# A change to a kernel

A Trainium2 kernel in raw Bass. Each change is traced through the code before it is run; then its result is given, and at the end why.

## The inputs

From the reference program:

~~~python
D_MODEL = 1024
BATCH = 1
SEQ = 512
DEPTH = 1
HEAD_DIM = 64
ROPE_DIM = HEAD_DIM // 4
ROPE_THETA = 500000.0
NORM_EPS = 1e-6
D_FF = 2816
NSA_HEADS = 8
NSA_KV_GROUPS = 2
NSA_HPG = NSA_HEADS // NSA_KV_GROUPS
CMP_BLOCK = 32
CMP_STRIDE = 16
CMP_HIDDEN = 2 * HEAD_DIM
SLC_BLOCK = 64
SLC_TOPN = 16
WIN = 512
Q_BLOCK = 128
FORCE = 1e9
DIL_PAIRS = ((128, 1), (512, 4), (2048, 16))
DIL_GROUPS = len(DIL_PAIRS)
DIL_HEADS = 4
DIL_BLOCK = 128
NSA_Q = NSA_HEADS * HEAD_DIM
NSA_KV = NSA_KV_GROUPS * HEAD_DIM
DIL_W = DIL_HEADS * HEAD_DIM
IN_SIZES = (NSA_Q, 6 * NSA_KV, 3 * NSA_HEADS, 3 * DIL_GROUPS * DIL_W, 2 * D_MODEL)
N_IN = sum(IN_SIZES)
NEG = -1e30
kernel_name = "hybrid_nsa_dilated_macaron_block"
_drawn_inputs = setup_inputs
def setup_inputs(seed: int = 0) -> dict:
    key = jax.random.key(seed)
    ks = jax.random.split(key, 20)
    f32 = jnp.float32
    def w(k, shape, fan_in):
        return jax.random.normal(k, shape, f32) * fan_in ** -0.5
    def gain(k, shape):
        return 1.0 + 0.02 * jax.random.normal(k, shape, f32)
    x = jax.random.normal(ks[0], (BATCH, SEQ, D_MODEL), f32)
    offset = jax.random.randint(ks[1], (BATCH, 1), 0, 4096, dtype=jnp.int32)
    positions = (offset + jnp.arange(SEQ, dtype=jnp.int32)[None, :]).astype(jnp.int32)
    return {
        "x": x,
        "positions": positions,
        "norm_ffn1": gain(ks[2], (DEPTH, D_MODEL)),
        "ffn1_w_in": w(ks[3], (DEPTH, D_MODEL, 2 * D_FF), D_MODEL),
        "ffn1_w_out": w(ks[4], (DEPTH, D_FF, D_MODEL), D_FF),
        "norm_mix": gain(ks[5], (DEPTH, D_MODEL)),
        "w_in": w(ks[6], (DEPTH, D_MODEL, N_IN), D_MODEL),
        "cmp_pos": 0.02 * jax.random.normal(ks[7], (DEPTH, 2, CMP_BLOCK, HEAD_DIM), f32),
        "cmp_w1": w(ks[8], (DEPTH, 2, CMP_BLOCK * HEAD_DIM, CMP_HIDDEN), CMP_BLOCK * HEAD_DIM),
        "cmp_w2": w(ks[9], (DEPTH, 2, CMP_HIDDEN, HEAD_DIM), CMP_HIDDEN),
        "w_branch_nsa": w(ks[10], (DEPTH, NSA_Q, D_MODEL), NSA_Q),
        "w_branch_dil": w(ks[11], (DEPTH, DIL_W, D_MODEL), DIL_W),
        "w_out": w(ks[12], (DEPTH, D_MODEL, D_MODEL), D_MODEL),
        "norm_ffn2": gain(ks[13], (DEPTH, D_MODEL)),
        "ffn2_w_in": w(ks[14], (DEPTH, D_MODEL, 2 * D_FF), D_MODEL),
        "ffn2_w_out": w(ks[15], (DEPTH, D_FF, D_MODEL), D_FF),
        "norm_final": gain(ks[16], (D_MODEL,)),
    }
def setup_inputs(seed=0):
    import zlib
    import numpy as np
    out = dict(_drawn_inputs(seed))
    spreads = {}
    factors = {'norm_ffn1': 6.455,
     'norm_mix': 8.0,
     'cmp_pos': 37.616,
     'norm_ffn2': 18.692,
     'norm_final': 8.163}
    for name, (base, spread) in spreads.items():
        noise = np.random.default_rng([zlib.crc32(name.encode()), seed]).standard_normal(out[name].shape)
        drawn = base * np.exp(spread * noise) if base else spread * noise
        out[name] = __import__('jax').numpy.asarray(drawn.astype(out[name].dtype))
    for name, factor in factors.items():
        out[name] = (out[name] * factor).astype(out[name].dtype)
    return out
~~~

## The kernel

This version passes the check below. Parts that the changes do not touch are left out, as marked.

~~~python
from contextlib import ExitStack
import numpy as np
import concourse.bass as bass
from concourse import mybir
ALU = mybir.AluOpType
ACT = mybir.ActivationFunctionType
AX = mybir.AxisListType
F32 = mybir.dt.float32
F32R = mybir.dt.float32r
BF16 = mybir.dt.bfloat16
I32 = mybir.dt.int32
P = 128
T = 512
D = 1024
FF = 2816
TT = T // P
KD = D // P
FT = FF // P
HALF = FT // 2
DH = 64
# ... lines 21 to 36 left out
SLOT = 16 * P
NG = 24
VCOL = 2 * P + NG
# ... lines 40 to 61 left out
def build(nc, x, positions, norm_ffn1, ffn1_w_in, ffn1_w_out, norm_mix, w_in, cmp_pos, cmp_w1, cmp_w2,
# ... lines 63 to 65 left out
    with outer:
        def sem(name):
            return outer.enter_context(nc.semaphore(name))
        def sb(name, shape, dt=F32, scope=outer):
            return scope.enter_context(nc.sbuf_tensor(name, shape, dt))
        xT = sb("xT", [P, KD, T])
        const = sb("const", [P, 2 * P + 4])
        vec_rows = sb("vec_rows", [64, P])
        norm_s = sb("norm_s", [P, 4, TT])
        rstd_col = sb("rstd_col", [P, TT])
        warm = sb("warm", [P, 1])
# ... lines 77 to 79 left out
        w_raw = sb("w_raw", [P, 2, KD * VCOL])
        w_hi = sb("w_hi", [P, 2, KD * VCOL], F32R)
        w_lo = sb("w_lo", [P, 2, KD * VCOL], F32R)
# ... lines 83 to 86 left out
        square = sb("square", [P, 2, T])
        tmp_a = sb("tmp_a", [P, T])
        tmp_b = sb("tmp_b", [P, T])
# ... lines 90 to 93 left out
        ident = const[:, 0:P]
        ones = const[:, P:2 * P]
        freq = const[:, 2 * P:2 * P + 1]
        with ExitStack() as scope:
            x_nat = sb("x_nat", [P, TT, D], F32, scope)
# ... lines 99 to 123 left out
        cmp_w1_tiles = [probs[:, :, :].rearrange("p a c -> p (a c)").rearrange("p (j h) -> p j h", h=P),
                        v_dil[:, :, :, :].rearrange("p a b c -> p (a b c)")[:, 0:SLOT].rearrange("p (j h) -> p j h", h=P)]
# ... lines 126 to 130 left out
        ps = outer.enter_context(nc.psum_tensor("ps", [P, 8, T], F32))
        def ktiles(w):
            return w.rearrange("(k p) c -> p k c", p=P)
        win = ktiles(w_in[0])
        MU = []
        def columns(cols, c):
            MU.append((c * len(cols) * KD, [((i * KD * c, KD, c), win[:, :, at:at + c])
                                            for i, at in enumerate(cols)], True))
# ... lines 139 to 146 left out
        for u in range(2):
            MU.append((SLOT, [((i * KD * P, KD, P), wq[:, :, g, (2 * u + i) * DH:(2 * u + i + 1) * DH], 0, g * DH)
# ... lines 149 to 151 left out
        def heads_swapped(cols):
            MU.append((SLOT, [((i * KD * P, KD, P), win[:, :, at + (DH - to):at + (DH - to) + DH], 0, to)
                              for i, at in enumerate(cols) for to in (0, DH)], True))
            return len(MU) - 1
        U_QK = [[(heads_swapped if g else lambda cols: columns(cols, P))(
            [DCOL + g * 256 + hp * P, DCOL + DW + g * 256 + hp * P]) for g in range(3)] for hp in range(2)]
        nsa_w = w_branch_nsa[0].rearrange("(g h d) c -> g d h c", g=2, d=DH)
        dil_w = ktiles(w_branch_dil[0])
        U_GM, U_BR = {}, {}
        def gate_unit(m):
            if m < KD:
                U_GM[m] = columns([MCOL + m * P, MCOL + D + m * P], P)
        gate_unit(0)
        gate_unit(1)
        for mm in range(KD // 2):
            gate_unit(2 * mm + 2)
            cs = slice(mm * 256, mm * 256 + 256)
            MU.append((6 * 256, [((0, 4, 256), nsa_w[0][:, :, cs], 0), ((0, 4, 256), nsa_w[1][:, :, cs], DH),
                                 ((1024, 2, 256), dil_w[:, :, cs])], True))
            U_BR[mm] = len(MU) - 1
            gate_unit(2 * mm + 3)
        wo = ktiles(w_out[0])
        U_WO = []
        for mm in range(KD // 2):
            cs = slice(mm * 256, mm * 256 + 256)
            MU.append((SLOT, [((h * 1024, 4, 256), wo[:, 4 * h:4 * h + 4, cs]) for h in range(2)], True))
# ... lines 178 to 181 left out
        N_UNITS = FFN2 + FU
        landed_at = []
        total = [0, 0]
        for j in range(N_UNITS):
            n = len(MU[j - MIX0][1]) if MIX0 <= j < FFN2 else 2
            total[j % 2] += 16 * n
            landed_at.append(total[j % 2])
# ... lines 189 to 194 stand in the diff
        vec_landed = sem("gains_and_cmp_pos_landed")
        x_landed = [sem(f"x_features_landed_{h}") for h in range(2)]
        gains_psum = sem("gains_in_psum")
        gains_ready = sem("gains_ready")
        pos_landed = sem("positions_landed")
        small_landed = sem("mixer_constants_landed")
        tokens_landed = sem("shifted_tokens_landed")
        out_landed = sem("out_landed")
        xt_psum = sem("x_transposed_in_psum")
        x_new = sem("residual_ready")
        g_hi = sem("xg_hi_ready")
        g_lo = sem("xg_lo_ready")
        sq_ready = sem("square_ready")
        acc_done = sem("square_added")
# ... lines 209 to 217 left out
        ffn_sems = [{n: sem(f"ffn{i}_{n}") for n in
# ... lines 219 to 276 left out
        CH = [("t", U_CTOK, 0, "tok0"), ("t", U_CTOK, 1, "tok1"), ("t", U_K, 0, "ks"), ("t", U_K, 1, "kw")]
# ... lines 278 to 295 left out
        def final_view(tt):
            return w_raw[:, tt // 2, (tt % 2) * D:(tt % 2) * D + D]
# ... lines 298 to 316 left out
        def width_of(j):
            if MIX0 <= j < FFN2:
                return MU[j - MIX0][0]
            return SLOT if j - (FFN2 if j >= FFN2 else 0) < FT else HALF * P
# ... lines 321 to 335 left out
        N_QKV = sum(c < N_CH3 for c, _, _ in PIECES)
# ... lines 337 to 350 left out
        def fill_of(c):
            return [n for n, (cc, _) in FILL.items() if cc == c]
# ... lines 353 to 367 left out
        def gate_args(m):
            return (tmp_a[:, :], tmp_b[:, :]) if m % 2 == 0 else (square[:, 0, :], square[:, 1, :])
        block = outer.enter_context(nc.Block())
        def load(sp, j, s, pieces):
            for piece in pieces:
# ... lines 373 to 375 left out
                dst = w_raw[p0:p0 + rows, s, at:at + k * c].rearrange("p (k c) -> p k c", k=k)
                if len(piece) > 3:
                    dst = dst[:, :, piece[3]:piece[3] + src.shape[2]]
                sp.dma_start(dst, src).then_inc(landed[s], 16)
        def sync_ffn(sp, base, wi, wd, before=None):
            wi, wd = ktiles(wi[0]), ktiles(wd[0])
            k0 = base
            def up(i, s, wait):
                f = 2 * i + s
                if wait:
# ... lines 386 to 394 stand in the diff
                    up(i, s, True)
            with sp.Fori(0, KD) as m:
                for s in range(2):
                    sp.wait_ge(lo_ready, k0 + FT + 2 * m + s - 1)
                    load(sp, None, (base + s) % 2,
                         [((0, 6, P), wd[:, s * HALF:s * HALF + 6, bass.ds(m * P, P)]),
                          ((6 * P, 5, P), wd[:, s * HALF + 6:(s + 1) * HALF, bass.ds(m * P, P)])])
# ... lines 402 to 412 stand in the diff
                load(sp, j, j % 2, pieces)
                if u == U_Q[0]:
                    sp.wait_ge(proj_read, 2)
                    for kv in range(2):
                        for par in range(2):
                            for g in range(2):
                                sp.dma_start(pool[par * DH:par * DH + DH, 12 + 2 * kv + g, 0:T - par],
                                             pool[g * DH:g * DH + DH, 10 + kv, par:T]).then_inc(tokens_landed, 16)
            sync_ffn(sp, FFN2, ffn2_w_in, ffn2_w_out)
            ov = out[0].rearrange("(t p) d -> p t d", p=P)
            for tt in range(TT):
                sp.wait_ge(fin_act, tt + 1)
                sp.wait_ge(fin_dve, tt + 1)
                sp.dma_start(ov[:, tt, :], final_view(tt)).then_inc(out_landed, 16)
            sp.wait_ge(out_landed, 16 * TT)
        def pool_squares(pe, n):
            for m in range(KD if n < 3 else KD - 1):
                v = KD * n + m
                pe.wait_ge(sq_ready, v + 1)
                if m == 0:
                    if n:
                        pe.wait_ge(col_psum, n)
                    nc.gpsimd.tensor_copy(sumsq[:, :], square[:, m % 2, :]).then_inc(acc_done, 1)
                else:
                    pe.wait_ge(acc_done, v)
                    nc.gpsimd.tensor_tensor(sumsq[:, :], sumsq[:, :], square[:, m % 2, :], ALU.add).then_inc(acc_done, 1)
        def pool_rope(pl, c):
            r = ROPED.index(c)
            x = pool[:, slot_of[CH[c][3]], :]
            pl.wait_ge(proj_read, c + 1)
            if r:
                pl.wait_ge(rope_done, r)
            for at in (0, DH):
                for i, j in ((0, 8), (8, 0)):
                    pl.dma_start(tmp_a[at + i:at + i + 8, :], x[at + j:at + j + 8, :]).then_inc(swap_landed, 16)
            nc.gpsimd.tensor_tensor(tmp_b[:, :], x, cos_t[:, :], ALU.mult).then_inc(cos_ready, 1)
            pl.wait_ge(swap_landed, 64 * (r + 1))
            nc.gpsimd.tensor_tensor(tmp_a[:, :], tmp_a[:, :], sin_t[:, :], ALU.mult).then_inc(sin_ready, 1)
            pl.wait_ge(cos_ready, r + 1)
            pl.wait_ge(sin_ready, r + 1)
            out_, a, b = pool[:, roped_slot[CH[c][3]], :], tmp_a[:, :], tmp_b[:, :]
# ... lines 454 to 456 left out
            nc.gpsimd.tensor_tensor(out_, a, b, ALU.add).then_inc(rope_done, 1)
        def pool_values_by_class(pl, c):
            _, _, tt, name = CH[c]
            pl.wait_ge(proj_read, c + 1)
            n = P // CLS
            for r in range(CLS):
                pl.dma_start(v_dil[tt * n:tt * n + n, r, int(name[2]), :],
# ... lines 464 to 469 stand in the diff
            pl.wait_ge(ffn_sems[0]["unit_done"], FU)
            pl.dma_start(mask[:, :], masks).then_inc(small_landed, 16)
            for kv, dst in enumerate(cmp_w1_tiles):
                pl.dma_start(dst, cmp_w1[0, kv].rearrange("(j q) h -> q j h", q=P)).then_inc(w1_landed, 16)
            pl.dma_start(w2[:, :, :], cmp_w2[0].rearrange("v h d -> h v d")).then_inc(small_landed, 16)
            nc.gpsimd.memset(k_cmp[:, :], 0.0)
            nc.gpsimd.memset(probs_t[:, :, :], 0.0).then_inc(padded, 1)
            for c in range(len(CH)):
                if c in ROPED:
                    pool_rope(pl, c)
                elif by_class(CH[c][3]):
                    pool_values_by_class(pl, c)
            pool_squares(pl, 2)
            pool_squares(pl, 3)
        def act_split(act, j, it=0):
            s, k = j % 2, j
            if j >= N_UNITS:
                return
            act.wait_ge(landed[s], landed_at[j] + 32 * it)
            if k >= 2:
                done, value = release(before_in_slot(j))
# ... lines 491 to 504 stand in the diff
            if KD * n + m0 >= 2:
                act.wait_ge(acc_done, v - 1)
            if n < 3:
                nc.scalar.activation(tile_of(xg_hi, m), tile_of(xT, m), ACT.Copy,
                                     scale=gains[:, n, bass.ds(m, 1)]).then_inc(g_hi, 1)
            nc.scalar.activation(square[:, m0 % 2, :], tile_of(xT, m), ACT.Square).then_inc(sq_ready, 1)
            if n == 3:
                nc.scalar.activation(tile_of(xT, m), tile_of(xT, m), ACT.Copy,
# ... lines 513 to 516 left out
        def act_ffn(act, i, base, norm):
            S = ffn_sems[i]
            def evac(f):
# ... lines 520 to 522 left out
                nc.scalar.activation(tile_of(p_hi, f), tmp_b[:, :], ACT.Copy).then_inc(S["prod_hi"], 1)
            act_std(act, norm)
            act_split(act, base + 2)
            act_split(act, base + 3)
            evac(0)
            evac(1)
            with act.Fori(1, FT // 2 - 1) as it:
                for s in range(2):
                    act_split(act, base + s + 2, it)
                    evac(2 * it + s)
            for s in range(2):
                act_split(act, base + FT + s)
# ... lines 535 to 539 left out
            with act.Fori(0, KD // 2 - 1) as it:
                for ml in range(2):
                    act_split(act, base + FT + 2 * ml + 2, 2 * it)
                    act_split(act, base + FT + 2 * ml + 3, 2 * it)
                    act_gain(act, norm + 1, ml, 2 * it)
            for ml in range(2):
                for h in range(2):
                    act_split(act, base + FU - 2 + 2 * ml + h)
                act_gain(act, norm + 1, KD - 2 + ml)
                if ml == 0:
                    nc.scalar.activation(warm[:, :], ones[:, 0:1], ACT.Sqrt)
# ... lines 551 to 565 left out
        def act_copy_probs(act, n):
# ... lines 567 to 570 left out
            if it[0] == "cmp":
                nc.scalar.activation(probs_t[0:NC, e, 0:T], ps[0:NC, 4, :], ACT.Copy).then_inc(pt_act, 1)
            else:
                nk = (it[3] + 1) * P if it[0] == "nsa" else T
                nc.scalar.activation(probs_t[:, e, 0:nk], ps[:, 4, 0:nk], ACT.Copy).then_inc(pt_act, 1)
        def act_y(act, n):
# ... lines 577 to 580 left out
            nc.scalar.activation(dst, src, ACT.Copy).then_inc(y_read, 1)
# ... lines 582 to 587 left out
        def act_split_y(act, c):
            act.wait_ge(y_read, c + 1)
            act.wait_ge(scores_psum, N_NSA + 8)
            nc.scalar.activation(y_parts[c][0][:, :], y[:, c, :], ACT.Copy).then_inc(y_hi_ready, 1)
        def act_attend(act, a, b):
            act_exp(act, a)
            act_exp(act, a + 1)
            for n in range(a, b):
# ... lines 596 to 599 left out
                    act_y(act, n - 1)
                c = filled(n - 1)
                if c is not None and ends_unit(c):
                    act_split(act, MIX0 + CH[c][1] + 2)
                if splits_y(n) is not None:
                    act_split_y(act, splits_y(n))
            act_y(act, b - 1)
            act_split_y(act, 5)
# ... lines 608 to 627 stand in the diff
                    act_split(act, MIX0 + 2)
                elif step[0] == "chunk":
                    if step[-1] != (0, KD // 2) and ends_unit(step[1]):
                        act_split(act, MIX0 + CH[step[1]][1] + 2)
                elif step[0] == "rstd":
                    act_std(act, 1)
                elif step[0] == "gates":
# ... lines 635 to 647 left out
            for m in range(KD):
                if m % 2 == 0 and m + 2 < KD:
                    act_split(act, MIX0 + U_GM[m + 2] + 2)
                act.wait_ge(merged_ready, m + 1)
                nc.scalar.activation(merged[m][0][:, :], gate_args(m)[0], ACT.Copy).then_inc(m_hi, 1)
                if m % 2:
                    act_split(act, MIX0 + U_BR[m // 2] + 2)
                if m + 2 < KD:
                    act_sigmoid(act, m + 2)
                    if m % 2:
                        act_split(act, MIX0 + U_GM[m + 2] + 2)
            for m in range(KD):
                act_gain(act, 2, m)
                if m % 2:
                    act_split(act, MIX0 + U_WO[m // 2] + 2)
            act_ffn(act, 1, FFN2, 2)
            for tt in range(TT):
# ... lines 665 to 668 left out
                nc.scalar.activation(final_view(tt)[:, 0:T], ps[:, 2 * tt, :], ACT.Copy,
# ... lines 670 to 675 left out
        V = nc.vector
        def dve_split(dve, j, it=0, half=None):
            s, k = j % 2, j
            if j >= N_UNITS:
                return
            w = width_of(j)
            c = slice(0, w) if half is None else slice(half * w // 2, (half + 1) * w // 2)
            dve.wait_ge(hi_ready, k + 1 + 2 * it)
# ... lines 684 to 689 stand in the diff
                dve.wait_ge(g_hi, v + 1)
                V.scalar_tensor_tensor(out=tile_of(xg_lo, m), in0=tile_of(xT, m), scalar=gains[:, n, bass.ds(m, 1)],
                                       in1=tile_of(xg_hi, m).bitcast(F32), op0=ALU.mult,
                                       op1=ALU.subtract).then_inc(g_lo, 1)
        def dve_rstd(dve, n):
            var, std, inv, t = (norm_s[:, i, :] for i in range(4))
            dve.wait_ge(col_psum, n + 1)
            V.tensor_scalar(var, ps[:, 7, 0:2 * TT].rearrange("p (t two) -> p t two", two=2)[:, :, 0],
                            1.0 / D, EPS, ALU.mult, ALU.add).then_inc(var_ready, 1)
# ... lines 699 to 707 left out
            for tt in range(TT):
                last = V.tensor_scalar(tmp_a[:, tt * P:tt * P + P], ident, rstd_col[:, tt:tt + 1], None, ALU.mult)
# ... lines 710 to 714 left out
        def dve_ffn(dve, i, base, norm):
            S = ffn_sems[i]
            def evac(f, s):
                dve.wait_ge(S["unit_done"], f + 1)
                V.tensor_tensor(tmp_a[:, :], ps[:, 2 * s, :], rstd_row[:, :], ALU.mult).then_inc(S["gate_scaled"], 1)
                if not (isinstance(f, int) and f == 0):
                    dve.wait_ge(S["prod_lo"], f)
                V.tensor_tensor(tmp_b[:, :], ps[:, 2 * s + 1, :], rstd_row[:, :], ALU.mult).then_inc(S["value_scaled"], 1)
                dve.wait_ge(S["silu_ready"], f + 1)
                dve.wait_ge(S["value_scaled"], f + 1)
                V.tensor_tensor(tmp_b[:, :], tmp_a[:, :], tmp_b[:, :], ALU.mult).then_inc(S["prod_ready"], 1)
                dve.wait_ge(S["prod_hi"], f + 1)
                V.tensor_tensor(tile_of(p_lo, f), tmp_b[:, :], tile_of(p_hi, f).bitcast(F32),
                                ALU.subtract).then_inc(S["prod_lo"], 1)
            def residual(m0, it=0):
                v = KD * (norm + 1) + m0 + it
                dve.wait_ge(S["unit_done"], FT + 2 * (m0 + it + 1))
                V.scalar_tensor_tensor(out=tile_of(xT, m0 + it), in0=ps[:, 4 + m0 % 2, :], scalar=0.5,
                                       in1=tile_of(xT, m0 + it), op0=ALU.mult, op1=ALU.add).then_inc(x_new, 1)
                dve_gain(dve, norm + 1, m0, it)
            dve_rstd(dve, norm)
            dve_split(dve, base + 2)
            dve_row(dve, norm)
            evac(0, 0)
            dve_split(dve, base + 3)
# ... lines 740 to 742 left out
            with dve.Fori(1, FT // 2 - 1) as it:
                for s in range(2):
                    dve_split(dve, base + s + 2, it)
                    evac(2 * it + s, s)
            for s in range(2):
                dve_split(dve, base + FT + s)
# ... lines 749 to 751 left out
            with dve.Fori(0, KD // 2 - 1) as it:
                for ml in range(2):
                    dve_split(dve, base + FT + 2 * ml + 2, 2 * it)
                    dve_split(dve, base + FT + 2 * ml + 3, 2 * it)
                    residual(ml, 2 * it)
            for ml in range(2):
                for h in range(2):
                    dve_split(dve, base + FU - 2 + 2 * ml + h)
                residual(KD - 2 + ml)
        def dve_rope_tables(dve, part):
# ... lines 762 to 766 left out
            elif part == 1:
                turns = tmp_a[:, :]
                link(dve, V.tensor_scalar(turns, angle, float(1 / (2 * np.pi)), MAGIC, ALU.mult, ALU.add))
                link(dve, V.tensor_scalar(turns, turns, MAGIC, None, ALU.subtract))
# ... lines 771 to 784 left out
        def dve_chunk(dve, c):
            kind, _, i, name = CH[c]
# ... lines 787 to 816 left out
        def dve_prepare(dve, n):
            it, e, b = ITEMS[n], n % 2, 2 * (n % 2)
            dve.wait_ge(scores_psum, n + 1)
            if it[0] == "cmp":
# ... lines 821 to 826 left out
                V.tensor_tensor(probs[:, e, 0:2 * P].rearrange("p (g q n) -> p g q n", g=2, q=TT), sc,
                                top.unsqueeze(3).broadcast_to([P, 2, TT, NC]), ALU.subtract).then_inc(bias_ready, 1)
# ... lines 829 to 840 left out
        def dve_factor(dve, n):
            it, e = ITEMS[n], n % 2
            dve.wait_ge(exp_ready, n + 1)
            if it[0] == "cmp":
                v = probs[:, e, 0:2 * P].rearrange("p (g q n) -> p g q n", g=2, q=TT)
                total, factor = (stat[:, e, j, :].rearrange("p (g q) -> p g q", g=2) for j in (2, 3))
                link(dve, V.tensor_reduce(total, v, AX.X, ALU.add))
                link(dve, V.tensor_scalar(stat[:, e, 2, :], stat[:, e, 2, :], 0.5, None, ALU.max))
                link(dve, V.reciprocal(stat[:, e, 0, :], stat[:, e, 2, :]))
                inv = stat[:, e, 0, :].rearrange("p (g q) -> p g q", g=2)
                V.tensor_tensor(factor, inv, head_gates(it[1], 0), ALU.mult).then_inc(factor_ready, 1)
                dve.wait_ge(factor_ready, n + 1)
                V.tensor_tensor(v, v, factor.unsqueeze(3).broadcast_to([P, 2, TT, NC]), ALU.mult).then_inc(scaled_ready, 1)
            elif it[0] == "nsa":
                _, hh, i, qt = it
                link(dve, V.reciprocal(stat[:, e, 0, 0:2], stat[:, e, 2, 0:2]))
                V.tensor_tensor(stat[:, e, 3, 0:2], stat[:, e, 0, 0:2], head_gates(hh, 1 + i)[:, :, qt],
                                ALU.mult).then_inc(factor_ready, 1)
                dve.wait_ge(factor_ready, n + 1)
                nk = (qt + 1) * P
                V.tensor_scalar(probs[:, e, 0:nk], probs[:, e, 0:nk], stat[:, e, 3, 0:1], None, ALU.mult)
                V.tensor_scalar(probs[:, e, T:T + nk], probs[:, e, T:T + nk], stat[:, e, 3, 1:2], None,
                                ALU.mult).then_inc(scaled_ready, 1)
            else:
                link(dve, V.tensor_tensor(stat[:, e, 2, 3:4], stat[:, e, 2, 0:1], stat[:, e, 2, 1:2], ALU.add))
                V.reciprocal(stat[:, e, 3, 0:1], stat[:, e, 2, 3:4]).then_inc(factor_ready, 1)
                dve.wait_ge(factor_ready, n + 1)
                v = probs[:, e, 0:T + 2 * P]
                V.tensor_scalar(v, v, stat[:, e, 3, 0:1], None, ALU.mult).then_inc(scaled_ready, 1)
# ... lines 870 to 879 left out
        def dve_split_y(dve, c):
            dve.wait_ge(y_hi_ready, c + 1)
            V.tensor_tensor(y_parts[c][1][:, :], y[:, c, :], y_parts[c][0][:, :].bitcast(F32),
                            ALU.subtract).then_inc(y_lo_ready, 1)
        def dve_attend(dve, a, b):
            dve_prepare(dve, a)
            dve_prepare(dve, a + 1)
# ... lines 887 to 897 stand in the diff
                if c is not None and ends_unit(c):
                    dve_split(dve, MIX0 + CH[c][1] + 2, half=0)
                c = filled(n - 2)
                if c is not None and ends_unit(c):
                    dve_split(dve, MIX0 + CH[c][1] + 2, half=1)
                if splits_y(n - 1) is not None:
                    dve_split_y(dve, splits_y(n - 1))
            if filled(b - 2) is not None:
# ... lines 906 to 926 stand in the diff
                    dve_rstd(dve, 1)
                    dve_split(dve, MIX0 + 2)
                elif step[0] == "row":
                    dve_row(dve, 1)
                    dve_chunk(dve, 0)
                    dve_chunk(dve, 1)
                    dve_chunk(dve, 2)
                elif step[0] == "chunk":
                    c = step[1]
                    if c > 2 and step[-1] != (0, KD // 2):
                        dve_chunk(dve, c)
                        if ends_unit(c) and c != C_Q + 3:
                            dve_split(dve, MIX0 + CH[c][1] + 2)
# ... lines 940 to 944 left out
                elif step[0] == "cmp_kv":
# ... lines 946 to 948 left out
                    dve_split(dve, MIX0 + CH[C_Q + 3][1] + 2)
# ... lines 950 to 952 left out
            for m in range(KD):
                if m % 2 == 0 and m + 2 < KD:
                    dve_split(dve, MIX0 + U_GM[m + 2] + 2)
# ... lines 956 to 964 left out
                V.tensor_tensor(merged[m][1][:, :], ga, merged[m][0][:, :].bitcast(F32),
                                ALU.subtract).then_inc(m_lo, 1)
                if m % 2:
                    dve_split(dve, MIX0 + U_BR[m // 2] + 2)
                if m + 2 < KD:
# ... lines 970 to 974 left out
                    if m % 2:
                        dve_split(dve, MIX0 + U_GM[m + 2] + 2)
            for m in range(KD):
                dve.wait_ge(wo_psum, m + 1)
                V.tensor_tensor(xT[:, m, :], ps[:, wo_bank(m), :], xT[:, m, :], ALU.add).then_inc(x_new, 1)
                dve_gain(dve, 2, m)
                if m % 2:
                    dve_split(dve, MIX0 + U_WO[m // 2] + 2)
# ... lines 983 to 985 left out
            for tt in range(TT):
                dve.wait_ge(fin_psum, tt + 1)
                V.tensor_scalar(final_view(tt)[:, T:D], ps[:, 2 * tt + 1, :], rstd_col[:, tt:tt + 1], None,
                                ALU.mult).then_inc(fin_dve, 1)
        mm = nc.tensor.matmul
        def three_pass(out, pairs, before=None, first=True, final=True):
            for i, ((ah, al), (bh, bl)) in enumerate(pairs):
                if before:
                    before(i)
                mm(out, ah, bh, start=(first and i == 0), stop=False)
                mm(out, ah, bl, start=False, stop=False)
                last = mm(out, al, bh, start=False, stop=(final and i == len(pairs) - 1))
            return last
        def wtile(s, at, c=P):
# ... lines 1000 to 1005 stand in the diff
        def pe_row(pe, n):
            pe.wait_ge(diag_ready, n + 1)
            for tt in range(TT):
                last = mm(ps[:, 6, tt * P:tt * P + P], ones, tmp_a[:, tt * P:tt * P + P], start=True, stop=True)
            last.then_inc(row_psum, 1)
        def part_of(hi_lo):
            return hi_lo[0][:, :], hi_lo[1][:, :]
        def pe_final(tt, m):
            return nc.tensor.transpose(ps[:, 2 * tt + m // 4, (m % 4) * P:(m % 4) * P + P],
                                       xT[:, m, tt * P:tt * P + P], ident)
# ... lines 1016 to 1023 left out
        def two_products(out, sl, before):
            for k in range(KD):
                before(k)
                for i in range(2):
                    last = three_pass(out[i], [(wtile(sl, (i * KD + k) * P), moving(k))], first=k == 0, final=k == KD - 1)
                    if k == KD - 1:
                        yield last
        def pe_ffn(pe, i, base, norm):
            S = ffn_sems[i]
# ... lines 1033 to 1044 stand in the diff
                    pe.wait_ge(S["gate_scaled"], f - 1)
                u, v = ([(wtile(sl, (i * KD + k) * P), moving(k)) for k in range(KD)] for i in range(2))
                three_pass(ps[:, 2 * s, :], u)
                if steps:
                    steps[0]()
                    three_pass(ps[:, 2 * s + 1, :], v[:KD // 2], final=False)
                    steps[1]()
                    three_pass(ps[:, 2 * s + 1, :], v[KD // 2:], first=False).then_inc(S["unit_done"], 1)
                    return
                if not (isinstance(f, int) and f < 2):
                    pe.wait_ge(S["value_scaled"], f - 1)
                three_pass(ps[:, 2 * s + 1, :], v).then_inc(S["unit_done"], 1)
            def down(m0, it=0, first=False, between=None):
                bank = ps[:, 4 + m0 % 2, :]
                v = KD * (norm + 1) + m0 + it
                if not first:
                    pe.wait_ge(x_new, v - 1)
                for h in range(2):
                    sl = (base + h) % 2
                    pe.wait_ge(lo_ready, k0 + FT + 2 * (m0 + it) + h + 1)
                    if first:
                        pe.wait_ge(S["prod_lo"], (h + 1) * HALF)
                    for t in range(HALF):
                        (ah, al), f = wtile(sl, t * P), h * HALF + t
                        mm(bank, ah, p_hi[:, f, :], start=(f == 0), stop=False)
                        mm(bank, ah, p_lo[:, f, :], start=False, stop=False)
                        last = mm(bank, al, p_hi[:, f, :], start=False, stop=(f == FT - 1))
# ... lines 1072 to 1075 left out
            up(1, 1, (lambda: pe_col(pe, norm), lambda: pe_row(pe, norm)))
# ... lines 1077 to 1086 left out
        def pe_chunk(pe, c, part=(0, KD)):
            kind, u, i, name = CH[c]
            sl = (MIX0 + u) % 2
# ... lines 1090 to 1094 left out
            if kind == "t":
                pairs = [(wtile(sl, (i * KD + k) * P), moving(k)) for k in range(*part)]
                last = three_pass(bank, pairs, first=part[0] == 0, final=part[1] == KD)
            else:
                def wm(t, k):
                    if name == "v":
                        return t[:, sl, k * VCOL:(k + 1) * VCOL]
                    return t[:, sl, 0:SLOT].rearrange("p (i k r) -> p i k r", i=2, k=KD)[:, :, k, :]
# ... lines 1103 to 1105 left out
                last = three_pass(out_, [((tokens(xg_hi, k), tokens(xg_lo, k)), (wm(w_hi, k), wm(w_lo, k)))
# ... lines 1107 to 1109 left out
        def add_masks(outs, kept, first=False):
            for out_ in outs:
                last = mm(out_, ident_b, kept, start=first, stop=not first)
            return last
        def pe_scores(pe, n):
# ... lines 1115 to 1117 left out
            if it[0] == "cmp":
# ... lines 1119 to 1121 left out
                for qt in range(TT):
                    for g in range(2):
                        rows = slice(g * DH, g * DH + DH)
                        last = mm(ps[:, b + g, qt * P:qt * P + NC], pool[rows, Q_RAW + hh, qt * P:qt * P + P],
# ... lines 1126 to 1128 left out
            if it[0] == "nsa":
                _, hh, i, qt = it
# ... lines 1131 to 1136 left out
                for g in range(2):
                    rows = slice(g * DH, g * DH + DH)
                    last = mm(ps[:, b + g, 0:nk], pool[rows, Q_ROPE + hh, qt * P:qt * P + P], pool[rows, keys, 0:nk],
# ... lines 1140 to 1144 left out
            _, hp, hl, c = it
# ... lines 1146 to 1149 left out
            cols = slice(c * P, c * P + P)
            add_masks([ps[:, b, :]], band_b[:, CLS - 1 - c:CLS - 1 - c + T], first=True)
            add_masks([ps[:, b + 1, 0:2 * P]], mask[:, P:3 * P], first=True)
            for g, out_, keys in ((1, ps[:, b + 1, 0:P], cols), (0, ps[:, b, :], slice(0, T)), (2, ps[:, b + 1, P:2 * P], cols)):
                half = 1 - hl if g else hl
                rows = slice(half * DH, half * DH + DH)
                last = mm(out_, pool[rows, QD[hp] + g, cols], pool[rows, KDS[hp] + g, keys], start=False, stop=(g != 1))
            last.then_inc(scores_psum, 1)
        def pe_transpose_probs(pe, n):
# ... lines 1159 to 1165 left out
            if it[0] == "cmp":
                for g in range(2):
                    for qt in range(TT):
                        at = (g * TT + qt) * NC
                        last = nc.tensor.transpose(ps[0:NC, 4 + g, qt * P:qt * P + P], probs[:, e, at:at + NC], ident)
                last.then_inc(trans_psum, 1)
                return
            for i in range(2):
                for kt in range(it[3] + 1 if it[0] == "nsa" else (TT, 2)[i]):
                    last = nc.tensor.transpose(ps[:, 4 + i, kt * P:kt * P + P],
                                               probs[:, e, i * T + kt * P:i * T + kt * P + P], ident)
            last.then_inc(trans_psum, 1)
        def pe_values(pe, n):
# ... lines 1179 to 1184 left out
            if it[0] == "cmp":
                for g in range(2):
                    last = mm(ps[g * DH:g * DH + DH, 6, :], v_cmp[:, g, :], probs_t[0:NC, e, g * T:g * T + T],
# ... lines 1188 to 1190 left out
            if it[0] == "nsa":
                _, hh, i, qt = it
                for kt in range(qt + 1):
                    for g in range(2):
                        last = mm(ps[g * DH:g * DH + DH, 6, qt * P:qt * P + P], v_nsa[:, kt, i, g * DH:g * DH + DH],
# ... lines 1196 to 1199 left out
            _, hp, hl, c = it
# ... lines 1201 to 1204 left out
            cols = slice(hp * P + hl * DH, hp * P + hl * DH + DH)
            terms = [(0, kt, kt * P) for kt in range(TT)] + [(1, c, T), (2, c, T + P)]
            for j, (g, kt, at) in enumerate(terms):
                last = mm(out_, v_dil[:, kt, g, cols], probs_t[:, e, at:at + P], start=(j == 0), stop=(j == len(terms) - 1))
            last.then_inc(pv_psum, 1)
        def pe_fill(pe, n):
            c, part = FILL[n]
            pe.wait_ge(lo_ready, MIX0 + CH[c][1] + 1)
            pe_chunk(pe, c, part)
        def pe_attend(pe, a, b):
# ... lines 1215 to 1225 left out
            pe.wait_ge(lo_ready, MIX0 + U_GM[2] + 1)
            pe.wait_ge(proj_read, len(CH))
            pe_merge_gate(pe, 2, 0)
            pe_values(pe, b - 1)
            pe_merge_gate(pe, 2, 1)
        def pe_merge_gate(pe, m, i):
            sl = (MIX0 + U_GM[m]) % 2
            last = three_pass(ps[:, merge_banks(m)[0][i], :], [(wtile(sl, (i * KD + k) * P), moving(k)) for k in range(KD)])
            if i:
# ... lines 1235 to 1241 stand in the diff
                    if m == KD - 1:
                        pe.wait_ge(gains_ready, 1)
# ... lines 1244 to 1252 stand in the diff
                    pe.wait_ge(lo_ready, MIX0 + 1)
                    for last in two_products((ps[:, 0, :], ps[:, 1, :]), MIX0 % 2,
                                             lambda k: pe.wait_ge(g_lo, KD + k + 1)):
                        last.then_inc(proj_psum, 1)
                elif step[0] == "chunk":
                    c = step[1]
                    pe.wait_ge(lo_ready, MIX0 + CH[c][1] + 1)
# ... lines 1260 to 1264 left out
                elif step[0] == "hidden":
# ... lines 1266 to 1268 left out
                    for kv in range(2):
                        for p in range(16):
                            last = mm(ps[0:DH, 7, kv * P:kv * P + P], probs_t[:, kv, p * DH:p * DH + DH],
                                      cmp_w1_tiles[kv][:, p, :], start=(p == 0), stop=(p == 15))
                        last.then_inc(hidden_psum, 1)
                elif step[0] == "hidden_t":
                    pe.wait_ge(hid_ready, 2)
                    for kv in range(2):
                        last = nc.tensor.transpose(ps[:, 7, 256 + kv * DH:256 + kv * DH + DH], hid[:, kv, :],
                                                   ident[0:DH, 0:DH])
                    last.then_inc(hidt_psum, 1)
                elif step[0] == "cmp_kv":
                    pe.wait_ge(hidt_ready, 1)
                    pe.wait_ge(small_landed, 16 * 2)
                    for g in range(2):
                        mm(ps[g * DH:g * DH + DH, 7, 384:384 + NC], w2[:, 0, :], hid_t[:, 0, g * NC:g * NC + NC],
                           start=True, stop=True)
                    for g in range(2):
                        last = mm(ps[0:NC, 7, g * DH:g * DH + DH], hid_t[:, 1, g * NC:g * NC + NC], w2[:, 1, :],
# ... lines 1288 to 1300 left out
            for p in range(KD // 2):
                for m in (2 * p + 2, None, 2 * p + 3):
                    if m is None:
                        j = MIX0 + U_BR[p]
                        pe.wait_ge(lo_ready, j + 1)
# ... lines 1306 to 1315 left out
                    elif 2 < m < KD:
                        pe.wait_ge(lo_ready, MIX0 + U_GM[m] + 1)
# ... lines 1318 to 1321 left out
            pe.wait_ge(lo_ready, MIX0 + U_WO[0] + 1)
            pe.wait_ge(merge_read, KD - 1)
            sl = (MIX0 + U_WO[0]) % 2
            for k in range(KD):
                pe.wait_ge(m_lo, k + 1)
                for m in range(2):
                    last = three_pass(ps[:, m, :], [(wtile(sl, k * 256 + m * P), part_of(merged[k]))],
# ... lines 1329 to 1331 left out
            for m in range(2, KD):
                sl = (MIX0 + U_WO[m // 2]) % 2
                pe.wait_ge(lo_ready, MIX0 + U_WO[m // 2] + 1)
                if m not in (4, 5):
                    pe.wait_ge(x_new, 2 * KD + m - 1)
                three_pass(ps[:, wo_bank(m), :], [(wtile(sl, k * 256 + (m % 2) * P), part_of(merged[k]))
# ... lines 1338 to 1340 left out
            for tt in range(TT):
                mm(ps[:, 7, 2 * tt:2 * tt + 2], sumsq[:, tt * P:tt * P + P], ones[:, 0:2], start=(tt == 0), stop=False)
            pe.wait_ge(x_new, KD * 4)
            for m in range(4, KD - 1):
                pe_final(2, m)
            pe.wait_ge(sq_ready, KD * 4)
            for tt in range(TT):
                last = mm(ps[:, 7, 2 * tt:2 * tt + 2], square[:, (KD - 1) % 2, tt * P:tt * P + P], ones[:, 0:2],
# ... lines 1349 to 1357 left out
_INS = ["x", "positions", "norm_ffn1", "ffn1_w_in", "ffn1_w_out", "norm_mix", "w_in", "cmp_pos", "cmp_w1",
        "cmp_w2", "w_branch_nsa", "w_branch_dil", "w_out", "norm_ffn2", "ffn2_w_in", "ffn2_w_out", "norm_final"]
def kernel(**inputs):
# ... lines 1361 to 1372 left out
    args.append(nc.dram_tensor("out_0", (1, T, D), F32, kind="ExternalOutput").ap())
# ... lines 1374 to 1376 left out
~~~

## The check

Each version is built for the chip and then run in the instruction-level simulator with its race detector on. The run must end, and the outputs must be finite and agree with the reference within bounds. A version can fail by a data race, a semaphore race, a deadlock, NaN or inf, wrong values, a read of memory that it has not written, or a refusal by the build. The simulator fills memory that was never written with NaN and refuses most reads of bytes that still belong to an earlier tile.

## Change 1, to the kernel above

~~~diff
--- before.py
+++ after.py
@@ -189,6 +189,10 @@
         landed = [sem("weights_landed_0"), sem("weights_landed_1")]
         hi_ready = sem("weight_hi_ready")
         lo_ready = sem("weight_lo_ready")
+        half_landed = sem("first_unit_half_landed")
+        half_hi = sem("first_unit_half_hi_ready")
+        half_lo = sem("first_unit_half_lo_ready")
+        cleared = sem("warm_up_operands_cleared")
         w1_landed = sem("cmp_w1_landed")
         hidden_psum = sem("cmp_hidden_in_psum")
         const_landed = sem("const_landed")
@@ -386,9 +390,9 @@
                     sp.wait_ge(lo_ready, k0 + f - 1)
                 load(sp, None, (base + s) % 2,
                      [((0, KD, P), wi[:, :, bass.ds(f * P, P)]), ((KD * P, KD, P), wi[:, :, bass.ds(f * P + FF, P)])])
-            for s in range(2):
-                if before:
-                    before(s)
+            if before:
+                before()
+            for s in range(1 if before else 0, 2):
                 up(0, s, base > 0)
             with sp.Fori(1, FT // 2) as i:
                 for s in range(2):
@@ -402,11 +406,12 @@
         @block.sync
         def _(sp):
             xv = x[0].rearrange("(t p) d -> p t d", p=P)
-            def x_half(h):
-                cols = slice(h * D // 2, (h + 1) * D // 2)
-                for tt in range(TT):
-                    sp.dma_start(x_nat[:, tt, cols], xv[:, tt, cols]).then_inc(x_landed[h], 16)
-            sync_ffn(sp, 0, ffn1_w_in, ffn1_w_out, x_half)
+            def x_halves():
+                for h in range(2):
+                    cols = slice(h * D // 2, (h + 1) * D // 2)
+                    for tt in range(TT):
+                        sp.dma_start(x_nat[:, tt, cols], xv[:, tt, cols]).then_inc(x_landed[h], 16)
+            sync_ffn(sp, 0, ffn1_w_in, ffn1_w_out, x_halves)
             for u, (_, pieces, _) in enumerate(MU):
                 j = MIX0 + u
                 sp.wait_ge(lo_ready, j - 1)
@@ -464,6 +469,7 @@
                              v_stage[r:P:CLS, tt, :]).then_inc(class_landed[tt], 16)
         @block.gpsimd
         def _(pl):
+            pl.wait_ge(x_landed[1], 16 * TT)
             pl.dma_start(cos_t[:, :].bitcast(I32), positions.broadcast_to([P, T])).then_inc(pos_landed, 16)
             pool_squares(pl, 0)
             pool_squares(pl, 1)
@@ -491,14 +497,26 @@
                 act.wait_ge(done, value + 2 * it)
             w = width_of(j)
             nc.scalar.activation(w_hi[:, s, 0:w], w_raw[:, s, 0:w], ACT.Copy).then_inc(hi_ready, 1)
+        def first_half(t, h):
+            return t[:, 0, 0:SLOT].rearrange("p (i k c) -> p i k c", i=2, k=KD)[:, :, h * KD // 2:(h + 1) * KD // 2, :]
+        def act_load_first(act, h, landed_):
+            wi = ktiles(ffn1_w_in[0])
+            for i in range(2):
+                act.dma_start(first_half(w_raw, h)[:, i],
+                              wi[:, h * KD // 2:(h + 1) * KD // 2, i * FF:i * FF + P]).then_inc(landed_, 16)
+        def act_split_first(act, h):
+            act.wait_ge((half_landed, landed[0])[h], 32)
+            nc.scalar.activation(first_half(w_hi, h), first_half(w_raw, h), ACT.Copy).then_inc((half_hi, hi_ready)[h], 1)
         def act_first_hi(act, m):
             act.wait_ge(xt_psum, m + 1)
             nc.scalar.activation(xg_hi[:, m, :], ps[:, m, :], ACT.Copy, scale=gains[:, 0, m:m + 1]).then_inc(g_hi, 1)
         def act_square(act, m):
-            act.wait_ge(x_new, m + 1)
-            if m >= 2:
+            if m < 2:
+                act.wait_ge(x_new, m + 1)
+            else:
                 act.wait_ge(acc_done, m - 1)
-            nc.scalar.activation(square[:, m % 2, :], xT[:, m, :], ACT.Square).then_inc(sq_ready, 1)
+            nc.scalar.activation(square[:, m % 2, :], xT[:, m, :] if m < 2 else ps[:, m, :],
+                                 ACT.Square).then_inc(sq_ready, 1)
         def act_gain(act, n, m0, it=0):
             m, v = m0 + it, KD * n + m0 + it
             act.wait_ge(x_new, v + 1)
@@ -608,20 +626,26 @@
         @block.scalar
         def _(act):
             act.dma_start(const[:, :], consts).then_inc(const_landed, 16)
+            act_load_first(act, 0, half_landed)
             for i, g in enumerate([norm_ffn1[0], norm_mix[0], norm_ffn2[0], norm_final]):
                 act.dma_start(vec_rows[i * KD:i * KD + KD, :], g.rearrange("(m p) -> m p", p=P)).then_inc(vec_landed, 16)
             act.dma_start(vec_rows[32:64, :], cmp_pos[0].rearrange("v (j r) d -> (v j) (r d)", r=2)).then_inc(vec_landed, 16)
+            act_load_first(act, 1, landed[0])
+            act.wait_ge(cleared, 1)
+            nc.scalar.activation(warm[:, :], warm[:, :], ACT.Copy)
             act.wait_ge(gains_ready, 1)
             for m in range(KD):
                 act_first_hi(act, m)
-                if m == 1:
-                    act_split(act, 0)
+                if m == 0:
+                    act_split_first(act, 0)
                 if m == 3:
-                    act_square(act, 0)
-                    act_square(act, 1)
+                    act_split_first(act, 1)
+                if m >= 3:
+                    act_square(act, m - 3)
+            act_square(act, KD - 3)
             act_split(act, 1)
-            for m in range(2, KD):
-                act_square(act, m)
+            act_square(act, KD - 2)
+            act_square(act, KD - 1)
             act_ffn(act, 0, 0, 0)
             for step in STEPS:
                 if step[0] == "first_chunks":
@@ -684,6 +708,10 @@
             lo = V.tensor_tensor(w_lo[:, s, c], w_raw[:, s, c], w_hi[:, s, c].bitcast(F32), ALU.subtract)
             if half != 0:
                 lo.then_inc(lo_ready, 1)
+        def dve_split_first(dve, h):
+            dve.wait_ge((half_hi, hi_ready)[h], 1)
+            V.tensor_tensor(first_half(w_lo, h), first_half(w_raw, h), first_half(w_hi, h).bitcast(F32),
+                            ALU.subtract).then_inc((half_lo, lo_ready)[h], 1)
         def dve_gain(dve, n, m0, it=0):
             m, v = m0 + it, KD * n + m0 + it
             if n < 3:
@@ -887,11 +915,11 @@
             dve.wait_ge(gate_ready, 1)
             dve_factor(dve, a)
             for n in range(a, b):
+                if n + 1 < b:
+                    dve_factor(dve, n + 1)
                 c = filled(n - 1)
                 if c is not None:
                     dve_chunk(dve, c)
-                if n + 1 < b:
-                    dve_factor(dve, n + 1)
                 dve_copy_probs(dve, n)
                 if n + 2 < b:
                     dve_prepare(dve, n + 2)
@@ -906,21 +934,25 @@
                 dve_split(dve, MIX0 + CH[filled(b - 2)][1] + 2, half=1)
         @block.vector
         def _(dve):
+            V.memset(warm[:, :], 0.0)
+            V.memset(tmp_b[:, :], 0.0).then_inc(cleared, 1)
             dve.wait_ge(const_landed, 16)
             dve.wait_ge(gains_psum, 1)
             V.tensor_copy(vec_cols[:, :], ps[:, 7, 0:64]).then_inc(gains_ready, 1)
             dve.wait_ge(gains_ready, 1)
             for m in range(KD):
-                if m == 2:
-                    dve_split(dve, 0)
                 dve.wait_ge(g_hi, m + 1)
                 V.scalar_tensor_tensor(out=xg_lo[:, m, :], in0=ps[:, m, :], scalar=gains[:, 0, m:m + 1],
                                        in1=xg_hi[:, m, :].bitcast(F32), op0=ALU.mult, op1=ALU.subtract).then_inc(g_lo, 1)
                 if m < 2:
                     V.tensor_copy(xT[:, m, :], ps[:, m, :]).then_inc(x_new, 1)
+                if m == 0:
+                    dve_split_first(dve, 0)
+                if m == 3:
+                    dve_split_first(dve, 1)
+            dve_split(dve, 1)
             for m in range(2, KD):
                 V.tensor_copy(xT[:, m, :], ps[:, m, :]).then_inc(x_new, 1)
-            dve_split(dve, 1)
             dve_ffn(dve, 0, 0, 0)
             for step in STEPS:
                 if step[0] == "rstd":
@@ -1000,6 +1032,8 @@
             return w_hi[:, s, at:at + c], w_lo[:, s, at:at + c]
         def pe_col(pe, n):
             pe.wait_ge(acc_done, KD * (n + 1))
+            if n == 0:
+                pe.wait_ge(x_new, KD)
             for tt in range(TT):
                 last = mm(ps[:, 7, 2 * tt:2 * tt + 2], sumsq[:, tt * P:tt * P + P], ones[:, 0:2], start=True, stop=True)
             last.then_inc(col_psum, 1)
@@ -1033,12 +1067,20 @@
             k0 = base
             def up(f, s, steps=()):
                 sl = (base + s) % 2
-                pe.wait_ge(lo_ready, k0 + f + 1)
+                if not (norm == 0 and isinstance(f, int) and f == 0):
+                    pe.wait_ge(lo_ready, k0 + f + 1)
                 if norm == 0 and isinstance(f, int) and f < 2:
                     pe.wait_ge(x_new, 2 * f + 2)
+                    if f == 1:
+                        pe.wait_ge(sq_ready, 2 * f + 2)
                 if isinstance(f, int) and f == 0:
-                    last = list(two_products((ps[:, 0, :], ps[:, 1, :]), sl,
-                                             lambda k: pe.wait_ge(g_lo, KD * norm + k + 1)))[1]
+                    def operands(k):
+                        if norm == 0 and k == 0:
+                            pe.wait_ge(half_lo, 1)
+                        if norm == 0 and k == KD // 2:
+                            pe.wait_ge(lo_ready, 1)
+                        pe.wait_ge(g_lo, KD * norm + k + 1)
+                    last = list(two_products((ps[:, 0, :], ps[:, 1, :]), sl, operands))[1]
                     last.then_inc(S["unit_done"], 1)
                     return
                 if not (isinstance(f, int) and f < 2):
@@ -1235,7 +1277,12 @@
                 last.then_inc(gm_psum, 1)
         @block.tensor
         def _(pe):
+            pe.wait_ge(cleared, 1)
+            for _ in range(2):
+                mm(ps[:, 6, :], tmp_b[:, 0:P], tmp_b[:, :], start=True, stop=True)
             pe.wait_ge(const_landed, 16)
+            pe.wait_ge(vec_landed, 16 * 5)
+            nc.tensor.transpose(ps[:, 7, 0:64], vec_rows[:, :], ident[0:64, 0:64]).then_inc(gains_psum, 1)
             for h in range(2):
                 pe.wait_ge(x_landed[h], 16 * TT)
                 for m in range(h * KD // 2, (h + 1) * KD // 2):
@@ -1244,9 +1291,6 @@
                     for tt in range(TT):
                         last = nc.tensor.transpose(ps[:, m, tt * P:tt * P + P], x_nat[:, tt, m * P:m * P + P], ident)
                     last.then_inc(xt_psum, 1)
-                if h == 0:
-                    pe.wait_ge(vec_landed, 16 * 5)
-                    nc.tensor.transpose(ps[:, 7, 0:64], vec_rows[:, :], ident[0:64, 0:64]).then_inc(gains_psum, 1)
             pe_ffn(pe, 0, 0, 0)
             for step in STEPS:
                 if step[0] == "first_chunks":
~~~

### Trace

1. The hunks in order.
- New semaphores `half_landed`, `half_hi`, `half_lo`, `cleared`.
- `sync_ffn`: FFN1 loads all of x first; SP no longer loads unit 0.
- `x_halves` replaces `x_half`.
- Pool waits on `x_landed[1]` before the positions DMA.
- `first_half`, `act_load_first`, `act_split_first`: slot 0 of `w_raw`/`w_hi` in two k halves. `act_square` reads `ps[:, m, :]` for m >= 2.
- Scalar block: unit 0 loads, a `warm` copy, reordered splits and squares.
- `dve_split_first` writes `w_lo` halves.
- `dve_attend`: `dve_factor(n + 1)` moves ahead of `dve_chunk`.
- Vector block: memsets of `warm` and `tmp_b`; `dve_split(dve, 1)` moves ahead of the xT copies.
- `pe_col(0)` waits `x_new >= KD`.
- PE `up`: per-half waits, `sq_ready >= 4` for f = 1.
- PE block: two warm-up matmuls into bank 6; the gains transpose into bank 7 comes first.

2. Unit 0 counts. `landed_at[0]` is 32 on `landed[0]`. `act_load_first(act, 1, landed[0])` issues two DMAs of 16, giving 32; half 0 gives 32 on `half_landed`. SP's loop `range(1, 2)` loads only unit 1 on `landed[1]`. Does unit 2 add to `landed[0]` too early? Its load waits `lo_ready >= k0 + f - 1 = 1`, raised by `dve_split_first(dve, 1)`, which waits `hi_ready >= 1`, raised after ACT's wait on `landed[0] >= 32`. The count is exact. `hi_ready` and `lo_ready` each still get one increment for unit 0, so unit 1 waits 2 as before.

3. Slot 0 reuse. Unit 2's DMA overwrites all of `w_raw` slot 0. The half 0 readers precede the half 1 readers in ACT and DVE program order, and `lo_ready` = 1 comes from the later DVE instruction. `first_half` shape is [P, 2, 4, 128]; the DMA destination `[:, i]` is [P, 4, 128], matching `wi[:, 4h:4h+4, i*FF:i*FF+P]`. PE reads k 0..3 after `half_lo >= 1`, k 4..7 after `lo_ready >= 1`. Both halves are written before use.

4. Warm-up. `V.memset(warm)` has no increment; `V.memset(tmp_b).then_inc(cleared, 1)` follows on the same engine. The Trainium skill, "PSUM — Partial Sum Buffer", states that the VectorE queue is strict FIFO; the passing code uses the same pairing in `memset(k_cmp)`, `memset(probs_t).then_inc(padded, 1)`, though on Pool. ACT and PE both wait `cleared >= 1`. The matmuls into `ps[:, 6, :]` are 512 fp32 columns, one bank, `start=True`; the later transposes into bank 6 follow on PE, where matmuls complete in order. DVE's next write of `tmp_b`, in `evac`, waits `unit_done`, after those matmuls. The later `Sqrt` into `warm` comes after ACT's wait `x_new >= 1`, which DVE raises after `g_hi >= 1`, an increment that follows the `warm` copy on ACT.

5. Bank 7. The gains transpose raises `gains_psum`; DVE copies it; the m = 7 transposes keep `pe.wait_ge(gains_ready, 1)`. Ordered.

6. The new PSUM readers. For m >= 2, bank m is now read by ACT twice (`act_first_hi`, `act_square`) and by DVE twice (`scalar_tensor_tensor`, `tensor_copy` to xT). The same skill page states that any two of the three engines on one bank and quadrant collide, a ScalarE read against a VectorE read included. Before the change ACT's only bank read finished before DVE's, by `dve.wait_ge(g_hi, m + 1)`, and the square read xT in SBUF after `x_new`.

7. ACT order: hi0, split0, hi1, hi2, hi3, split1, sq0, hi4, sq1, hi5, sq2, hi6, sq3, hi7, sq4, sq5, `act_split(1)`, sq6, sq7. DVE order: stt0, copy0, split0, stt1, copy1, stt2, stt3, split1, stt4..stt7, `dve_split(1)`, copy2..copy7.

8. Is sq2 kept apart from stt2 on bank 2? sq2 waits only `acc_done >= 1`, which follows sq0 and `x_new >= 1` (copy0). sq1 waited `x_new >= 2` (copy1). stt2 comes after copy1 on DVE, and nothing ACT waits on follows stt2. So sq2 and stt2 have no semaphore between them. Likewise sq3/stt3, sq4/stt4, sq5/stt5, where `acc_done` chains only through Pool and ACT. In time, sq2 needs hi5 and a Pool copy first, so stt2 is probably finished, but no line orders them.

9. Copies against squares. `dve_split(dve, 1)` waits `hi_ready >= 2`, raised by `act_split(act, 1)` after sq5. So copy2..copy5 follow sq2..sq5; that placement is deliberate. sq6 and sq7 come after `act_split(1)` on ACT; copy6 and copy7 come after the split on DVE. sq6 waits `acc_done >= 5`, sq7 `acc_done >= 6`; copy6 and copy7 wait on nothing. stt6 and stt7 are also unordered against sq6 and sq7. ACT reads of banks 6 and 7 and DVE reads of banks 6 and 7 run in the same window: DVE does a 2048-wide subtract and four copies, ACT waits on Pool adds of about a microsecond each. This is a read-read bank conflict with no ordering line.

10. PE overwrites of the x banks. `up(0)` writes banks 0, 1 after `x_new >= 2`; hi0, hi1 precede via `g_lo`; sq0, sq1 read xT. `up(1)` writes banks 2, 3 after `x_new >= 4` (copy3) and `sq_ready >= 4` (sq3). `pe_col(0)` writes bank 7 after `acc_done >= 8` (sq7 done) and `x_new >= 8` (copy7 done). `pe_row` writes bank 6 after that, `down` banks 4, 5 later still. Every write-after-read is closed; only reader pairs stay open.

11. Deadlock? PE needs `half_lo` (split0 after stt0), `lo_ready` 1 (after stt3, needs ACT split1 after hi3), `g_lo` k + 1. ACT sq0 needs `x_new` 1, available after hi0. sq2 needs Pool, which waits `x_landed[1] >= 64`, a DMA with no dependency. `up(1)` needs copy3, after `dve_split(1)`, after `act_split(1)`, after sq5, needing `acc_done >= 4`. No cycle. The body of `release(before_in_slot(j))` is left out.

12. `dve_attend` reorder. `dve_factor(n + 1)` waits `exp_ready >= n + 2` before `dve_chunk(c)` raises `proj_read`. The lines that place `act_exp(n + 2)` and the fills are left out; `act_exp(n + 1)` depends on `dve_prepare(n + 1)`, issued in the previous trip, so no printed line forms a cycle.

13. Weighing. Counts, first reads and writes close in steps 2 to 5, 10 and 11. The open item is steps 8 and 9: ACT `Square` reading `ps[:, m, :]` while DVE reads the same bank, with no semaphore between them on any schedule, first on bank 2, most plainly on banks 6 and 7. The added waits in `pe_col` and `up` guard only PE's reads and writes. The check counts a PSUM bank conflict as a race, and the skill counts two readers on different engines as one, so the forecast is a data race; a pass follows only if two reads are not flagged.

Verdict before the run: it fails with a data race (chance of passing: 36 in 100).

### Result

The version failed with a data race.

~~~text
PsumBankConflict: PSUM bank conflict (core 0): Activation READ(ps) and the earlier DVE READ(ps) both use PSUM bank 2, partitions 0-31, and nothing orders them: the earlier instruction is DVE instruction #9 and engine Activation is only synchronized with DVE instructions through #8.
Prior Instruction I-1681 : DVE TensorScalarPtr wait:S[xg_hi_ready]>=3 out=[dt.float32r@xg_lo_set+1024:[[4096, 128], [1, 512]]] in=[dt.float32@ps_set+1024:[[4096, 128], [1, 512]], dt.float32@vec_cols_set+2:[[64, 128], [1, 1]], dt.float32@xg_hi_set+1024:[[4096, 128], [1, 512]]] op0=AluOpType.mult reverse0=False op1=AluOpType.subtract reverse1=False apply_transpose=False is_tensor_scalar_addr=False is_scalar_tensor_tensor=True is_tensor_tensor_scan=False negate_second_output=False  update:S[xg_lo_ready]++1
Current Instruction I-733 : ACT Activation wait:S[square_added]>=1 out=[dt.float32@square_set:[[1024, 128], [1, 512]]] in=[dt.float32@ps_set+1024:[[4096, 128], [1, 512]], 0, 1, 0] func=ActivationFunctionType.Square  update:S[square_ready]++1
~~~

## Trying a fix

Step 8 found it: I-733 is `act_square(act, 2)`, waiting only `acc_done` 1; I-1681 is the bank 2 `scalar_tensor_tensor`, DVE #9, one past #8, `copy1`. Squares need `g_lo` m + 1. Step 9's pairs, copy6 and copy7 against their squares, need `sq_ready` on DVE.

~~~diff
--- before.py
+++ after.py
@@ -516,4 +516,5 @@
             else:
                 act.wait_ge(acc_done, m - 1)
+                act.wait_ge(g_lo, m + 1)
             nc.scalar.activation(square[:, m % 2, :], xT[:, m, :] if m < 2 else ps[:, m, :],
                                  ACT.Square).then_inc(sq_ready, 1)
@@ -953,4 +954,5 @@
             dve_split(dve, 1)
             for m in range(2, KD):
+                dve.wait_ge(sq_ready, m + 1)
                 V.tensor_copy(xT[:, m, :], ps[:, m, :]).then_inc(x_new, 1)
             dve_ffn(dve, 0, 0, 0)
~~~

Each bank from 2 to 7 is now read in the order `act_first_hi`, DVE subtract, square, copy. No cycle appears: the subtract for m needs only `act_first_hi` for m and the two half splits, all ahead of that square on ACT, and squares 6 and 7 need no copy. Both semaphores rise on one engine in order. The remaining risk is the moved `dve_factor(n + 1)`, whose partners are partly left out and which the first fault may have hidden. Chance of passing: 83 in 100.

The patched version passed the check.

The run confirms that the two waits cure the fault and that the moved `dve_factor(n + 1)`, a risk the forecast tied to left-out lines, brought no failure; the patched version was not run on a chip. The `sq_ready` wait adds nothing for banks 2 to 5, where `dve_split(dve, 1)` already ordered the copies. Given up is the overlap of each of squares 2 to 7 with the subtract of its own bank or of an earlier one, and of squares 6 and 7 with their copies. Neither wait was tested alone.

## Why change 1 failed

The deciding rule is in the Trainium skill, "PSUM — Partial Sum Buffer": two engines on one bank and quadrant at the same time collide, reads against reads included. The passing kernel squared `xT` in SBUF after `x_new`, so its one ScalarE read per bank, in `act_first_hi`, was ordered by `dve.wait_ge(g_hi, m + 1)`.

On a chip an overlap raises `PSUM_COLLISION` and the readers can get wrong data; whether these two overlap there was not run.

The trace in hindsight. Step 8 decided it, and step 6 holds the rule that it needed. The result settles step 13's doubt: the checker flags two reads of one bank from different engines that nothing orders. Step 10 gives a wrong reason for `hi1`: at k = 0, `up(0)` writes bank 1 after only `g_lo >= 1`. What orders `hi1` before that write is `x_new >= 2`, since `copy1` follows `stt1`, which waits `g_hi >= 2`; the order that the step claims still holds. Step 9's further pairs, squares against copies on banks 6 and 7, never showed in a message of their own; the patched version orders them as well. Steps 11 and 12 rested on left-out lines (`release`, the placement of `act_exp` and the fills); the patched version keeps that code and ends in the simulator.

To carry over. When a change adds an access to a PSUM bank, list every other engine's access to the same 32-partition quadrants of that bank, reads included. Find the wait, or the chain of waits, that orders each pair, both those before and those after the new access.
